# A change to a kernel

A Trainium2 kernel in raw Bass. Each change is traced through the code before it is run; then its result is given, and at the end why.

## The inputs

From the reference program:

~~~python
D_MODEL = 1024
BATCH = 1
SEQ = 256
DEPTH = 1
D_CONV = D_MODEL // 2
D_POOL = D_MODEL // 2
D_SC = D_MODEL // 2
CONV_A_K = 31
SC_K = 3
POOL_WINDOWS = (2, 4, 8, 16)
N_POOL_GROUPS = len(POOL_WINDOWS)
POOL_GROUP_DIM = D_POOL // N_POOL_GROUPS
POOL_OUT_DIM = D_MODEL // N_POOL_GROUPS
MAX_WINDOW = max(POOL_WINDOWS)
N_BRANCH = 3
PROJ_SPLITS = (D_CONV, 2 * D_CONV, 2 * D_CONV + D_POOL, 2 * D_CONV + D_POOL + D_SC,
               2 * D_CONV + D_POOL + 2 * D_SC, 2 * D_CONV + D_POOL + 3 * D_SC)
D_IN_PROJ = 2 * D_CONV + D_POOL + 3 * D_SC + N_BRANCH * D_MODEL
N_MEM = 256
XATTN_HEADS = 4
XATTN_HEAD_DIM = D_MODEL // XATTN_HEADS
MOE_GROUPS = 4
EXPERTS_PER_GROUP = 4
N_EXPERTS = MOE_GROUPS * EXPERTS_PER_GROUP
EXPERT_TOP_K = 2
D_EXPERT = D_MODEL // 4
EPS = 1e-6
DEPTH_2 = 2
N_MIXERS = 2
N_NSA_LAYERS = (DEPTH_2 + 1) // 2
N_DIFF_LAYERS = DEPTH_2 // 2
HEAD_DIM = 64
ROPE_DIM = HEAD_DIM // 4
ROPE_THETA = 500000.0
NSA_HEADS = D_MODEL // HEAD_DIM
def setup_inputs(seed=0):
    out = dict(first_inputs(seed))
    for name, value in second_inputs(seed + 1).items():
        if name != "x":
            out[name + "_2"] = value
    return out
def setup_inputs(seed=0):
    import zlib
    import numpy as np
    out = dict(_drawn_inputs(seed))
    spreads = {}
    factors = {'ln_a_g': 2.955,
     'ln_a_b': 2.871,
     'pool_scale': 4.573,
     'norm_x_g': 8.0,
     'norm_mem_g': 4.842,
     'b_rg': 8.0,
     'b_re': 8.0,
     'norm_f_g': 3.289,
     'ln_mix_g_2': 8.0,
     'ln_mlp_g_2': 2.886,
     'b_ada_2': 2.696,
     'nsa_b_gate_2': 8.0,
     'nsa_q_gain_2': 8.0,
     'nsa_k_gain_2': 8.0,
     'nsa_pe_k_2': 8.0,
     'nsa_pe_v_2': 3.385,
     'diff_q_gain_2': 8.0,
     'diff_k_gain_2': 8.0,
     'diff_lk1_2': 3.752,
     'diff_lq2_2': 8.0,
     'diff_lk2_2': 8.0,
     'diff_subln_g_2': 172.739}
    for name, (base, spread) in spreads.items():
        noise = np.random.default_rng([zlib.crc32(name.encode()), seed]).standard_normal(out[name].shape)
        drawn = base * np.exp(spread * noise) if base else spread * noise
        out[name] = __import__('jax').numpy.asarray(drawn.astype(out[name].dtype))
    for name, factor in factors.items():
        out[name] = (out[name] * factor).astype(out[name].dtype)
    return out
~~~

## The kernel

This version passes the check below. Parts that the changes do not touch are left out, as marked.

~~~python
from contextlib import ExitStack
import numpy as np
import concourse.bass as bass
from concourse import mybir
F32 = mybir.dt.float32
F32R = mybir.dt.float32r
BF16 = mybir.dt.bfloat16
I32 = mybir.dt.int32
ALU = mybir.AluOpType
ACT = mybir.ActivationFunctionType
AXX = mybir.AxisListType.X
P = 128
T = 256
D = 1024
KB = D // P
EPS = 1e-6
RAW = 6
SPL = 4
PE_W = 2048
BANKS = 4
# ... lines 21 to 24 left out
HID = 256
# ... lines 26 to 36 left out
LOOP_STEPS, LOOP_TRIPS = 4, 3
# ... lines 38 to 95 left out
def VEC_SOURCES(a):
    def rows(v):
        return v.rearrange("(b f) -> b f", f=P)
    src = {"mix_g": rows(a["norm_mix_g"][0]), "conv_b": rows(a["conv_a_b"][0]), "ln_g": rows(a["ln_a_g"][0]),
           "ln_b": rows(a["ln_a_b"][0]), "pool_s": rows(a["pool_scale"][0]), "x_g": rows(a["norm_x_g"][0]),
           "mem_g": rows(a["norm_mem_g"][0]), "ffn_g": rows(a["norm_ffn_g"][0]), "f_g": rows(a["norm_f_g"]),
           "mix2_g": a["ln_mix_g_2"].rearrange("l (b f) -> (l b) f", f=P),
           "mlp2_g": a["ln_mlp_g_2"].rearrange("l (b f) -> (l b) f", f=P),
           "conv_c": a["conv_c_w"][0].rearrange("k (b f) -> (k b) f", f=P), "cond": rows(a["c_2"][0]),
           "subln": a["diff_subln_g_2"]}
    out = [(VEC[n], s) for n, s in src.items()]
    out.append((P, a["conv_a_w"][0].rearrange("k (b f) -> (k b) f", f=P)))
    out.append((2 * P, a["b_ada_2"].rearrange("l (b f) -> (l b) f", f=P)))
    out.append((2 * P + 96, a["nsa_pe_k_2"][0].rearrange("(j l) d -> j (l d)", l=2)))
    out.append((2 * P + 112, a["nsa_pe_v_2"][0].rearrange("(j l) d -> j (l d)", l=2)))
    return out
GAIN_ROWS = [("q_gain", "nsa_q_gain_2"), ("k_gain", "nsa_k_gain_2"), ("dq_gain", "diff_q_gain_2"), ("dk_gain", "diff_k_gain_2")]
N_VEC_DMA = 18
# ... lines 114 to 127 left out
class Chain:
    def __init__(self, eng, sem, turn):
        self.eng, self.sem, self.turn, self.n = eng, sem, turn, 0
    def did(self, ins):
        ins.then_inc(self.sem, 1)
        self.n += 1
    def settle(self):
        self.eng.wait_ge(self.sem, self.turn.at("chain", self.n))
def panel_plan(a):
    def cols(w, n0, n=HID):
        return w[:, n0:n0 + n].rearrange("(k p) n -> p k n", p=P)
    def rows(w, r0, n=HID):
# ... lines 140 to 160 left out
    moe = [gate(0), up(0)]
# ... lines 162 to 178 left out
    add("d_k", [cols(d_in, D + i * HID) for i in range(4)])
    add("d_v", [cols(d_in, 2 * D + i * HID) for i in range(4)])
    add("d_o", [cols(a["diff_w_out_2"][0], i * HID) for i in range(4)])
    add("mlp1", mlp(1))
# ... lines 183 to 189 stand in the diff
                    ("moe_head", 1), ("moe_up0", 1), ("router", 1), ("moe", 53), ("f_stat", 1), ("n_stat", 1), ("n_q", 3), ("n_rot0", 1), ("n_q3", 1), ("n_rot1", 1), ("n_ks", 1), ("n_rot2", 1), ("n_kw", 1),
                    ("n_rot3", 1), ("n_kc", 1), ("n_rot4", 1), ("n_rot5", 1), ("n_sums", 1), ("n_gate", 1), ("cmp_hid_k", 1),
# ... lines 192 to 201 left out
def program(nc, a, out):
    plan, PN = panel_plan(a)
    FL, FL_N = fill_plan()
    ctx = ExitStack()
    with ctx:
        def sb(name, shape, dt=F32):
            return ctx.enter_context(nc.sbuf_tensor(name, shape, dt))
        sems = {}
        SHARED = {"squared": (4, ("x", "ffn", "f", "m0", "d", "m1")), "summed": (1, ("x", "ffn", "n", "f", "m0", "d", "m1")),
# ... lines 211 to 217 stand in the diff
        def shared(name):
            tag, _, what = name.partition("_")
            if tag in SPLITS and what in ("hi", "ready"):
# ... lines 221 to 225 left out
        def sig(name, n):
            return S(name), n + shared(name)[1]
        def S(name):
            name = shared(name)[0]
            if name not in sems:
                sems[name] = ctx.enter_context(nc.semaphore(name))
            return sems[name]
        w_hi = [sb(f"w_hi{i}", [P, PE_W], F32R) for i in range(SPL)]
        with ExitStack() as landing:
            raw = [landing.enter_context(nc.sbuf_tensor(f"raw{i}", [P, PE_W], F32)) for i in range(RAW)]
        w_lo = [sb(f"w_lo{i}", [P, PE_W], F32R) for i in range(RAW)]
        x_t = sb("x_t", [P, KB, T])
        h_hi_all = sb("h_hi", [P, KB, T + 2], F32R)
        h_lo_all = sb("h_lo", [P, KB, T + 2], F32R)
        h_hi, h_lo = h_hi_all[:, :, 0:T], h_lo_all[:, :, 0:T]
# ... lines 241 to 246 left out
        ident, ones = const["ident"], const["ones"]
        ident_b = sb("ident_b", [P, P], BF16)
        causal_b = sb("causal_b", [P, P], BF16)
        cmp_b = sb("cmp_b", [P, 32], BF16)
        zero_b = sb("zero_b", [1, 512], BF16)
        vec_in = sb("vec_in", [P, 3, P])
# ... lines 253 to 258 stand in the diff
        f_gain2 = sb("f_gain2", [P, KB])
        router_w = sb("router_w", [P, KB, 20])
        router_b = sb("router_b", [P, 20])
        gate_w = sb("gate_w", [P, KB, 48])
# ... lines 263 to 271 left out
        NBLK = 66
        arena = sb("arena", [P, NBLK * T])
        def blk(i, n=1):
            return arena[:, i * T:(i + n) * T].rearrange("p (b t) -> p b t", b=n)
# ... lines 276 to 278 left out
        acc = [ctx.enter_context(nc.psum_tensor(f"acc{i}", [P, 512], F32)) for i in range(4)]
        def bank(f):
            return ring[:, (f % BANKS) * 512:(f % BANKS + 1) * 512]
# ... lines 282 to 284 left out
        def vcol(name, i=0):
            return vec[:, 0, VEC[name] + i:VEC[name] + i + 1]
        X_IN, M_IN, SQ = 0, 8, 16
        GATES, MEM_T, KEYS, A_PAD, SIG, CX, CB, MERGED = 0, 24, 32, 40, 45, 49, 53, 57
# ... lines 289 to 292 left out
        SQX, Q, X_P, X_PT = 40, 48, 0, 4
# ... lines 294 to 338 left out
        lam = sb("lam", [P, 4])
# ... lines 340 to 345 left out
        ROW_STEPS = (0, 1, 4, 5)
# ... lines 347 to 350 left out
        def moe_fill(e):
            rows = 2 * sum(s < e - 1 for s in ROW_STEPS)
# ... lines 353 to 371 left out
        def loads(sp, turn):
            sp.dma_start(const["ident"][:], a["k_ident"]).then_inc(S("ident_landed"), 16)
            x_rows = a["x"][0].rearrange("(t p) n -> p t n", p=P)
            for t in range(2):
                sp.dma_start(flat(0, t * D, D), x_rows[:, t, :]).then_inc(S(f"x_landed{t}"), 16)
# ... lines 377 to 389 stand in the diff
            _, k, n = plan[p].shape
            sp.dma_start(raw[p % RAW][:, 0:k * n].rearrange("p (k n) -> p k n", k=k), plan[p])\
              .then_inc(S(f"raw_landed{p % RAW}"), 16)
        LIMIT = len(plan)
        def drained_wait(eng, f):
            eng.wait_ge(S(f"drained{f % BANKS}"), f // BANKS + 1)
        block = ctx.enter_context(nc.Block())
        @block.sync
# ... lines 398 to 404 stand in the diff
            for n in range(4):
                c, t = divmod(n, 2)
                drained_wait(sp, FL["out_t"] + n)
                sp.dma_start(out[0][t * P:(t + 1) * P, c * 512:(c + 1) * 512], flat(0, n * 512, 512))\
                  .then_inc(S("stored"), 16)
            sp.wait_ge(S("stored"), 64)
        @block.gpsimd
        def _(pool):
            nc.gpsimd.memset(eps[:], EPS).then_inc(S("pads"), 1)
# ... lines 414 to 540 left out
        def _(pe):
            turn = Turn()
            use = {"acc": 0}
            def mm(dst, lhs, rhs, start, stop, **kw):
                return nc.tensor.matmul(dst, lhs, rhs, start=start, stop=stop, **kw)
            def open_fill(f):
                if f >= BANKS:
                    pe.wait_ge(S(f"drained{f % BANKS}"), turn.at("bank", f // BANKS))
            def keep_busy(f, n):
                open_fill(f)
                for _ in range(n):
                    mm(bank(f)[:, 0:T], ident[:], ident[:].unsqueeze(1).to_broadcast([P, 2, P]), True, True)
            def open_panel(p):
                pe.wait_ge(S("panel_split"), turn.at("panel", p + 1))
# ... lines 555 to 570 left out
            def linear_first(panels, f, ready):
                for i in range(len(panels)):
                    open_panel(panels[i])
                    open_fill(f + i)
                for k in range(KB):
                    ready(k)
                    for i, p in enumerate(panels):
                        wh = w_hi[p % SPL][:].rearrange("p (k n) -> p k n", k=KB)
                        wl = w_lo[p % RAW][:].rearrange("p (k n) -> p k n", k=KB)
                        for b in range(2):
                            o, c = bank(f + i)[:, b * T:(b + 1) * T], slice(b * P, (b + 1) * P)
                            mm(o, wh[:, k, c], h_hi[:, k, :], k == 0 and b == 0, False, skip_group_check=True)
                            mm(o, wh[:, k, c], h_lo[:, k, :], False, False, skip_group_check=True)
                            last = mm(o, wl[:, k, c], h_hi[:, k, :], False, k == KB - 1, skip_group_check=True)
                        if k == KB - 1:
                            last.then_inc(S("panel_done"), 1)
            def raw_first(tag, p, dst, sums):
                open_panel(p)
                wh = w_hi[p % SPL][:].rearrange("p (k n) -> p k n", k=KB)
                wl = w_lo[p % RAW][:].rearrange("p (k n) -> p k n", k=KB)
                n = T if tag in ("x", "ffn") else T + 2
                for k in range(KB):
                    pe.wait_ge(*sig(tag + "_raw_ready", k + 1))
                    hi, lo = h_hi_all[:, k, 0:n], h_lo_all[:, k, 0:n]
# ... lines 595 to 606 left out
            def raw_next(tag, p, dst):
                open_panel(p)
                wh = w_hi[p % SPL][:].rearrange("p (k n) -> p k n", k=KB)
                wl = w_lo[p % RAW][:].rearrange("p (k n) -> p k n", k=KB)
                n = T if tag in ("x", "ffn") else T + 2
                for k in range(KB):
                    hi, lo = h_hi_all[:, k, 0:n], h_lo_all[:, k, 0:n]
# ... lines 614 to 622 left out
            def first_blocks(p, f, blocks, ready):
# ... lines 624 to 626 left out
                wh = w_hi[p % SPL][:].rearrange("p (k n) -> p k n", k=KB)
                wl = w_lo[p % RAW][:].rearrange("p (k n) -> p k n", k=KB)
# ... lines 629 to 637 left out
            def linear_last(tag, p, f):
                open_panel(p)
                open_fill(f)
                wh = w_hi[p % SPL][:].rearrange("p (k n) -> p k n", k=KB)
                wl = w_lo[p % RAW][:].rearrange("p (k n) -> p k n", k=KB)
# ... lines 643 to 649 left out
            def linear_rows(p, f, dst=None, halves=False):
                open_panel(p)
                wh = w_hi[p % SPL][:].rearrange("p (k n) -> p k n", k=KB)
                wl = w_lo[p % RAW][:].rearrange("p (k n) -> p k n", k=KB)
# ... lines 654 to 665 left out
                last.then_inc(S("panel_done"), 1)
            def h_ready(sem):
                def ready(k):
                    if k % 2 == 0:
                        pe.wait_ge(*sig(sem, k // 2 + 1))
                return ready
            def block_ready(sem):
# ... lines 673 to 678 stand in the diff
                for i in range(together if split is not None else 0, FL_N[name]):
                    if raw and i == FL_N[name] - 1:
                        linear_last(norm, PN[name] + i, FL[name] + i)
                    else:
                        linear(PN[name] + i, FL[name] + i, KB, 2, lambda k: h_hi[:, k, :], lambda k: h_lo[:, k, :],
                               ready if i == 0 else None)
            def stat_sums(tag):
# ... lines 686 to 691 left out
                mm(bank(f)[:, 0:T], ones[:], sq[:, 7], False, True).then_inc(S(tag + "_summed"), 1)
            def stats(tag, src, sem, n=KB):
                f = FL[tag + "_stat"]
                open_fill(f)
                for k in range(n):
                    if n < KB and k == 0:
                        pe.wait_ge(S(sem), 1)
                    elif n == KB and k % 2 == 0:
                        pe.wait_ge(*sig(sem, k // 2 + 1))
                    last = mm(bank(f)[:, 0:T], ones[:], src(k), k == 0, k == n - 1)
                last.then_inc(S(tag + "_summed"), 1)
            pe.wait_ge(S("ident_landed"), 16)
            def turn_rows(dst, at0, sem):
                for i in range(4):
                    for b in range(2):
                        for t in range(2):
                            src = arena[:, at0 + t * D + (2 * i + b) * P:at0 + t * D + (2 * i + b + 1) * P]
                            last = nc.tensor.transpose(dst(i)[:, b * T + t * P:b * T + (t + 1) * P], src, ident[:])
                    last.then_inc(S(sem), 1)
            keep_busy(FL["x_t"], 4)
# ... lines 712 to 733 stand in the diff
            for i in range(FL_N["gates"] - 1):
                linear(PN["gates"] + i, FL["gates"] + i, KB, 2, lambda k: h_hi[:, k, :], lambda k: h_lo[:, k, :])
# ... lines 736 to 1072 left out
            def n_values(u):
# ... lines 1074 to 1085 left out
                if br == 1:
# ... lines 1087 to 1090 left out
                    last.then_inc(S("n_o_done"), 1)
            for u in range(HEADS):
                if u + 2 < HEADS:
# ... lines 1094 to 1100 stand in the diff
                    turn_three(acc[2 + o], n_p(u, o)).then_inc(S("n_turned"), 1)
                if u > 0:
# ... lines 1103 to 1111 left out
            def mlp(l):
                name = f"mlp{l}"
                hi, lo = (lambda k: h_hi[:, k, :]), (lambda k: h_lo[:, k, :])
# ... lines 1115 to 1149 left out
            rotate_d(7)
            head_sums("d_sums", [(4 * (x // 2) + g, x) for x in range(4) for g in range(4)],
# ... lines 1152 to 1158 stand in the diff
            linear_rows(PN["d_v"] + 2, d_v_fill(2), halves=True)
            def last_values(steps):
# ... lines 1161 to 1163 left out
                wh = w_hi[p % SPL][:].rearrange("p (k n) -> p k n", k=KB)
                wl = w_lo[p % RAW][:].rearrange("p (k n) -> p k n", k=KB)
# ... lines 1166 to 1182 left out
            def d_values(h):
# ... lines 1184 to 1192 left out
                mm(dst[:, P:T], v[:, 1], d_pt(h)[:, T:T + P], False, True).then_inc(S("d_o_done"), 1)
            for h in range(DIFF_HEADS):
# ... lines 1195 to 1198 left out
                sem = ("d_pt_even", "d_pt_odd")[h % 2]
                if h >= 2:
                    pe.wait_ge(S(sem), h // 2)
                if h == 0:
# ... lines 1203 to 1209 stand in the diff
                    if h < 3:
                        last_values(range(2 * h + 10, 2 * h + 12))
                    else:
                        busy_turn(h + 1, 1)
            def s_sums(name, pairs):
                return head_sums(name, [(j, x) for j in pairs for x in range(2)], lambda j, i: blk(SQX + 2 * j, 2)[:, i],
                                 lambda j: pe.wait_ge(S("s_squared"), j + 1), "sum_heads")
            s_sums("s_sums", (0, 1, 2)).then_inc(S("summed_s_sums"), 1)
# ... lines 1218 to 1224 stand in the diff
            spread_pairs((0, 1, 2))
            keep_busy(FL["d_o"], 4)
# ... lines 1227 to 1247 left out
        def _(act):
            turn = Turn()
            made = {"hi": 0}
            def func(dst, src, fn, **kw):
                return nc.scalar.activation(dst, src, fn, **kw)
            def ahead(p):
                while made["hi"] < min(p + SPL, LIMIT):
                    q = made["hi"]
                    r = q // RAW + 1
                    act.wait_ge(S(f"raw_landed{q % RAW}"), 16 * r if turn.reg is None
                                else turn.reg * (16 * turn.step["panel"] // RAW) + 16 * r)
                    if q >= SPL:
                        act.wait_ge(S("panel_done"), turn.at("panel", q - SPL + 1))
                    n = plan[q].shape[1] * plan[q].shape[2]
                    func(w_hi[q % SPL][:, 0:n], raw[q % RAW][:, 0:n], ACT.Copy).then_inc(S("hi_made"), 1)
                    made["hi"] += 1
# ... lines 1264 to 1268 left out
            def squares_of(tag, src, sq, ready, before=None):
                for j in range(KB // 2):
                    if before is not None and j < KB // 2:
                        ahead(before + j)
                    ready(j)
                    func(sq[:, 2 * j:2 * j + 2], src[:, 2 * j:2 * j + 2], ACT.Square).then_inc(S(tag + "_squared"), 1)
                func(note[:, 15:16], ones[:, 0:1], ACT.Sqrt)
# ... lines 1276 to 1313 left out
            def root_of(f, n, rows=P):
                func(norm[0:rows, 1, :], bank(f)[0:rows, 0:T], ACT.Sqrt, scale=1.0 / n, bias=eps[0:rows])\
                    .then_inc(S(f"drained{f % BANKS}"), 1)
            def root(tag, n=D):
# ... lines 1318 to 1324 stand in the diff
                act.wait_ge(S(f"x_landed{t}"), 16)
                last = func(blk(SQ + 4 * t, 4), flat(0, t * D, D).rearrange("p (b t) -> p b t", b=4), ACT.Square, accum_out=stat[:, t:t + 1])
            last.then_inc(S("early_steps"), 1)
            act.wait_ge(S("early_steps"), 1)
# ... lines 1329 to 1343 stand in the diff
                take("c_b", i, blk(CB, 4)[:, 2 * i:2 * i + 2])
            act.wait_ge(S("pads"), 5)
# ... lines 1346 to 1350 left out
            def mem_high(pairs):
                for j in pairs:
                    act.wait_ge(S("mem_scaled"), j + 1)
                    if j < 3:
                        act.wait_ge(*sig("gates_input_used", 2 * j + 2))
                    func(h_hi[:, 2 * j:2 * j + 2, :], blk(MEM_T, 8)[:, 2 * j:2 * j + 2], ACT.Copy).then_inc(S("mem_hi"), 1)
# ... lines 1357 to 1401 left out
            def x_exp(h):
                f = s_fill(h)
                act.wait_ge(S("x_max"), h + 1)
                for t in range(2):
                    last = func(blk(X_P + 2 * (h % 2), 2)[:, t], bank(f)[:, t * T:(t + 1) * T], ACT.Exp,
                                bias=stat[:, 4 * h + t:4 * h + t + 1], accum_out=stat[:, 4 * h + 2 + t:4 * h + 3 + t])
# ... lines 1408 to 1431 left out
            raw_act("ffn", lambda j: drained_wait(act, FL["x_o"] + j), lambda b: vcol("ffn_g", b), before=PN["x_o"])
            high_parts("ffn", h_hi, blk(SQX, 8), None,
                       lambda b: act.wait_ge(*sig("moe_input_used", b + 1)) if b < KB - 1 else act.wait_ge(S("panel_done"), PN["moe"] + 1))
# ... lines 1435 to 1438 left out
            func(note[:, 13:14], ones[:, 0:1], ACT.Exp)
            act.wait_ge(S("group_logits"), 1)
            func(route[:, :, 24:28], route[:, :, 20:24], ACT.Exp).then_inc(S("group_exp"), 1)
# ... lines 1442 to 1447 stand in the diff
                func(hid(e % 2), bank(f)[:], ACT.Silu).then_inc(S(f"drained{f % BANKS}"), 1)
# ... lines 1449 to 1452 left out
            def take_rows(g):
                for i in range(2):
                    f = rows_fill(g) + i
                    act.wait_ge(S("gates_spread"), 2 * g + i + 1)
                    func(flat(GATE_ROWS, (2 * g + i) * 512, 512), bank(f)[:], ACT.Copy).then_inc(S(f"drained{f % BANKS}"), 1)
# ... lines 1458 to 1525 left out
            def compressed(i, name, dst):
# ... lines 1527 to 1531 left out
                func(dst, src if i == 0 else src.rearrange("p (g n) -> p g n", g=4), ACT.Silu,
                     bias=hid_b[:, i:i + 1]).then_inc(S(f"drained{f % BANKS}"), 1)
# ... lines 1534 to 1550 left out
            func(hid_v.rearrange("p (g n) -> p g n", g=4)[:, :, NC:16], const["cmp_mask"][:, 31:32].unsqueeze(1).to_broadcast([P, 4, 1]),
                 ACT.Copy, scale=0.0).then_inc(S("cmp_padded"), 1)
# ... lines 1553 to 1558 left out
            def both_exp(f, dst, at):
                for o in range(2):
                    p = dst(o)
                    func(p[:, 0:P], bank(f + o)[:, 0:P], ACT.Exp, bias=stat[:, at + 2 * o:at + 2 * o + 1],
                         accum_out=stat[:, at + 4 + 2 * o:at + 5 + 2 * o])
# ... lines 1564 to 1570 stand in the diff
            def out_hi(k):
                act.wait_ge(S("n_o_done"), 2 * k + 2)
                func(h_hi[:, 2 * k:2 * k + 2, :], acc[k % 2][:].rearrange("p (b t) -> p b t", b=2), ACT.Copy).then_inc(S("no_hi"), 1)
            n_exp(0)
            n_exp(1)
            ahead(PN["n_vw"])
            act.wait_ge(S("panel_done"), PN["n_vw"] + 1)
            func(blk(N_VW, 2), acc[1][:].rearrange("p (b t) -> p b t", b=2), ACT.Copy)
            act.wait_ge(S("cmp_turned"), 1)
            func(pt_cmp[:, :, 0:P], acc[2][:].rearrange("p (g t) -> p g t", g=4), ACT.Copy).then_inc(S("cmp_pt_even"), 1)
            for u in range(HEADS):
                act.wait_ge(S("n_turned"), 2 * u + 1)
                func(n_pt(u, 0), acc[2][:, 0:3 * P], ACT.Copy).then_inc(S("n_pt_even"), 1)
# ... lines 1584 to 1588 left out
            def mlp(l, before, last_norm=False):
# ... lines 1590 to 1593 left out
                def chunk_act(c, p):
                    if c < 2:
                        act.wait_ge(*sig(f"m{l}_raw_taken", c + 1))
                        for b in range(2):
                            last = func(hid(c)[:, b * T:(b + 1) * T], hid(c)[:, b * T:(b + 1) * T], ACT.Relu,
                                        bias=raw_shift[:, c, b:b + 1])
# ... lines 1600 to 1628 left out
            for j in range(8):
# ... lines 1630 to 1638 left out
                func(blk(D_Q + 2 * j, 2), bank(f)[:].rearrange("p (b t) -> p b t", b=2), ACT.Identity,
                     scale=k_scaled[:, j // 4:j // 4 + 1]).then_inc(S("d_evicted"), 1)
# ... lines 1641 to 1643 left out
            def take_v(i):
# ... lines 1645 to 1649 left out
                if i == 3:
                    func(vals, acc[1][:].rearrange("p (t n) -> p t n", t=2), ACT.Copy).then_inc(S("d_o_out"), 1)
                elif i == 2:
                    for t in range(2):
                        func(vals[:, t], bank(f + t)[:, 0:T], ACT.Copy).then_inc(S(f"drained{(f + t) % BANKS}"), 1)
                else:
                    func(vals, bank(f)[:].rearrange("p (t n) -> p t n", t=2), ACT.Copy).then_inc(S(f"drained{f % BANKS}"), 1)
# ... lines 1657 to 1659 left out
            act.dma_start(flat(D_HEADS, 0, 2 * P), a["k_spread_heads"]).then_inc(S("s_table_landed"), 16)
            take_v(1)
            act.wait_ge(S("lam_dots"), 1)
# ... lines 1663 to 1669 stand in the diff
            def d_out(k):
                act.wait_ge(S("d_o_done"), 2 * k + 2)
                o = acc[k % 2][:].rearrange("p (b t) -> p b t", b=2)
                func(blk(SQX + 2 * k, 2), o, ACT.Square).then_inc(S("s_squared"), 1)
                func(blk(D_Q + 2 * k, 2), o, ACT.Copy).then_inc(S("d_o_out"), 1)
            d_exp(0)
            d_exp(1)
            for h in range(DIFF_HEADS):
                if h % 2 == 0:
                    act.wait_ge(S("d_turned"), h + 1)
                    func(d_pt(h), acc[2][:, 0:3 * P], ACT.Copy).then_inc(S("d_pt_even"), 1)
# ... lines 1681 to 1706 left out
        def _(dve):
            turn = Turn()
            chain = Chain(dve, S("dve_chain"), turn)
            made = {"lo": 0}
            tt, ts, stt = nc.vector.tensor_tensor, nc.vector.tensor_scalar, nc.vector.scalar_tensor_tensor
            def ahead(p):
                while made["lo"] < min(p + SPL, LIMIT):
                    q = made["lo"]
                    dve.wait_ge(S("hi_made"), turn.at("panel", q + 1))
                    n = plan[q].shape[1] * plan[q].shape[2]
                    tt(w_lo[q % RAW][:, 0:n], raw[q % RAW][:, 0:n], w_hi[q % SPL][:, 0:n].bitcast(F32), ALU.subtract)\
                        .then_inc(S("panel_split"), 1)
                    made["lo"] += 1
            def done(name, i):
                p = PN[name] + i
                ahead(p)
                dve.wait_ge(S("panel_done"), turn.at("panel", p + 1))
            def drains(ins, f):
                ins.then_inc(S(f"drained{f % BANKS}"), 1)
            def inverse(tag):
                drained_wait(dve, FL[tag + "_stat"])
                chain.did(nc.vector.reciprocal(norm[:, 2, :], norm[:, 1, :]))
            def sums_wait(stage, k, p):
                if k < 3:
# ... lines 1731 to 1744 stand in the diff
                chain.settle()
                def low(b):
                    dve.wait_ge(*sig(tag + "_hi", b + 1))
                    if shift is None:
                        last = tt(h_lo[:, b, :], blk(mid, 8)[:, b], h_hi[:, b, :].bitcast(F32), ALU.subtract)
                    else:
                        last = stt(h_lo[:, b, :], blk(mid, 8)[:, b], shift(b), h_hi[:, b, :].bitcast(F32), ALU.add, ALU.subtract)
                    last.then_inc(S(tag + "_ready"), 1)
                for b in range(KB):
# ... lines 1754 to 1759 stand in the diff
                low(KB - 2)
                low(KB - 1)
            def raw_low(tag, blocks, gain, shifts=None):
# ... lines 1763 to 1769 left out
            def raw_take(tag, n, p, src, dst, fills=None, add=False):
                dve.wait_ge(S("panel_done"), p + 1)
# ... lines 1772 to 1791 left out
            def lows(src, hi, lo, sem_hi, sem_ready, shift=None, nb=KB):
                for j in range(nb // 2):
                    s = slice(2 * j, 2 * j + 2)
                    dve.wait_ge(*sig(sem_hi, j + 1))
                    if shift is None:
                        tt(lo[:, s, :], src[:, s], hi[:, s, :].bitcast(F32), ALU.subtract).then_inc(S(sem_ready), 1)
# ... lines 1798 to 1801 left out
            for i in range(4):
                f = FL["x_t"] + i
                dve.wait_ge(S("x_turned"), i + 1)
                drains(nc.vector.tensor_copy(x_t[:, 2 * i:2 * i + 2, :].rearrange("p b t -> p (b t)"), bank(f)[:]), f)
            dve.wait_ge(S("early_steps"), 2)
            chain.did(nc.vector.reciprocal(stat[:, 2:4], stat[:, 2:4]))
            chain.settle()
# ... lines 1809 to 1827 stand in the diff
                done("a_val", i)
# ... lines 1829 to 1836 stand in the diff
                drained_wait(dve, FL["c_x"] + i)
                drains(tt(c_pad[:, 2 * i:2 * i + 2, 2:2 + T], bank(f)[:].rearrange("p (b t) -> p b t", b=2),
                          blk(CX, 4)[:, 2 * i:2 * i + 2], ALU.mult), f)
            drained_wait(dve, FL["a_val"] + 1)
# ... lines 1841 to 2031 left out
            R = lambda i, n: route[:, :, i:i + n]
# ... lines 2033 to 2042 left out
            part = R(72, 16).rearrange("p t (g e) -> p t g e", g=4)
# ... lines 2044 to 2067 left out
            def ada(l, n):
                g = 32 * l + n
                land = g // 2 + 1
                dve.wait_ge(S(f"ada_landed{n % 2}"), 16 * land if turn.reg is None
                            else turn.reg * (16 * LOOP_STEPS) + 16 * land)
                k = n % KB
                if g >= 1:
                    dve.wait_ge(S("ada_used"), turn.at("piece", g))
                piece, so_far, done_at = flat(ADA_RAW, (n % 2) * ADA_W, ADA_W), flat(ADA, 0, ADA_W), flat(ADA, ADA_W, ADA_W)
                if k == 0:
                    last = ts(so_far, piece, cond[:, k:k + 1], None, ALU.mult)
                else:
                    last = stt(done_at if k == KB - 1 else so_far, piece, cond[:, k:k + 1], so_far, ALU.mult, ALU.add)
                last.then_inc(S("ada_used"), 1)
# ... lines 2082 to 2091 left out
            def expert_act(e, p):
# ... lines 2093 to 2095 left out
                row = flat(GATE_ROWS, row_at(e), T).unsqueeze(1).to_broadcast([P, 2, T])
# ... lines 2097 to 2103 left out
            def expert_lo(e):
                dve.wait_ge(S("act_hi"), turn.at("step", e + 1))
                s = slice(2 * (e % 2), 2 * (e % 2) + 2)
                tt(e_lo[:, s, :].rearrange("p b t -> p (b t)"), hid(2 + e % 2),
                   e_hi[:, s, :].rearrange("p b t -> p (b t)").bitcast(F32), ALU.subtract).then_inc(S("act_split"), 1)
            def expert_step(e):
# ... lines 2110 to 2116 left out
                for n in pieces[-1:]:
                    ada(0, n)
# ... lines 2119 to 2133 stand in the diff
            def modulation(l):
                drained_wait(dve, mod_fill(l, TURNS - 1))
                chain.did(tt(mods[:, l, :], mods[:, l, :], vec[:, 2, 48 * l:48 * l + 48], ALU.add))
# ... lines 2137 to 2141 left out
            for k in range(4):
                sums_wait(0, k, PN["moe"] + 3 * EXPERTS - 1)
# ... lines 2144 to 2194 left out
            def norm_n(j):
                dve.wait_ge(S("spread_n_spread"), N_ORDER.index(j) + 1)
                scale = n_spread_bank(j).rearrange("p (b t) -> p b t", b=2)
# ... lines 2198 to 2243 left out
            def both_max(f, at, sem):
                nc.vector.tensor_reduce(stat[:, at:at + 4:2], two_banks(f, 0, P), AXX, ALU.max, negate=True)
# ... lines 2246 to 2252 stand in the diff
            z = route[:, :, 0:HEADS]
            f = FL["cmp_score"]
# ... lines 2255 to 2259 left out
            drains(last, f)
# ... lines 2261 to 2264 left out
            drains(nc.vector.tensor_copy(blk(V_CMP)[:, 0], bank(f)[:, 0:T]), f)
# ... lines 2266 to 2313 left out
            def mlp(l, before):
# ... lines 2315 to 2321 left out
                def chunk_lo(c):
                    dve.wait_ge(S("chunk_hi"), turn.at("step", CHUNKS * l + c + 1))
                    s = slice(2 * (c % 2), 2 * (c % 2) + 2)
                    tt(e_lo[:, s, :].rearrange("p b t -> p (b t)"), hid(2 + c % 2),
                       e_hi[:, s, :].rearrange("p b t -> p (b t)").bitcast(F32), ALU.subtract).then_inc(S("chunk_split"), 1)
# ... lines 2327 to 2342 left out
                chunk_lo(0)
                ahead(PN[name])
# ... lines 2345 to 2353 stand in the diff
                ahead(PN[name] + 3)
                for c in range(1, CHUNKS - 1):
# ... lines 2356 to 2393 left out
            nc.vector.reciprocal(norm[:, 2, :], norm[:, 1, :]).then_inc(S("d_inverse"), 1)
            dve.wait_ge(S("d_roped"), 8)
            for k, j in enumerate(D_ORDER):
                view = blk(D_Q + 2 * j, 2)
                dve.wait_ge(S("spread_d"), j + 1)
                last = tt(view, view, d_spread_bank(j).rearrange("p (b t) -> p b t", b=2), ALU.mult)
# ... lines 2400 to 2406 stand in the diff
                for i in range(2):
                    drained_wait(dve, d_s_fill(h) + i)
                z = stat[:, at + 4:at + 8]
# ... lines 2410 to 2418 left out
                last.then_inc(S("d_probs"), 1)
# ... lines 2420 to 2485 left out
~~~

## The check

Each version is built for the chip and then run in the instruction-level simulator with its race detector on. The run must end, and the outputs must be finite and agree with the reference within bounds. A version can fail by a data race, a semaphore race, a deadlock, NaN or inf, wrong values, a read of memory that it has not written, or a refusal by the build. The simulator fills memory that was never written with NaN and refuses most reads of bytes that still belong to an earlier tile.

## Change 1, to the kernel above

~~~diff
--- before.py
+++ after.py
@@ -183,7 +183,7 @@
     return plan, first
 def fill_plan():
     first, count, at = {}, {}, 0
-    for name, n in (("x_t", 4), ("a_gate", 2), ("a_val", 2), ("mem_stat", 1),
+    for name, n in (("x_t", 4), ("mix_gain", 1), ("a_gate", 2), ("a_val", 2),
                     ("c_x", 2), ("c_c", 2), ("c_b", 2), ("u_pool", 2), ("gates", 12), ("x_k", 4), ("x_v", 1), ("ln_stat", 1), ("x_v1", 1), ("lv_stat", 1),
                     ("x_v2", 2), ("c_out", 4), ("a_out", 4), ("w_o", 4), ("x_stat", 1),
                     ("x_q", 2), ("x_s0", 1), ("x_q2", 1), ("x_s1", 1), ("x_t0", 1), ("x_q3", 1), ("x_att", 2 * X_HEADS - 3), ("x_o", 4), ("ffn_stat", 1),
@@ -211,7 +211,7 @@
                   "scaled": (KB, ("ffn", "n", "m0", "d", "m1")), "hi": (KB, ("ffn", "n", "m0", "d", "m1")),
                   "ready": (KB, ("ffn", "n", "m0", "d", "m1")), "raw_hi": (KB, ("x", "ffn", "m0", "d", "m1")),
                   "raw_ready": (KB, ("x", "ffn", "m0", "d", "m1")), "raw_taken": (2, ("m0", "d", "m1")),
-                  "exp": (1, ("group", "expert", "cmp", "lam")), "silu": (1, ("moe", "cmp")), "inverse": (1, ("n", "d", "s")),
+                  "exp": (1, ("group", "expert", "cmp", "lam")), "silu": (1, ("moe", "cmp")), "table_landed": (16, ("d", "s")), "probs": (16, ("n", "d")), "scored": (16, ("n", "d")), "max": (16, ("n", "d")), "inverse": (1, ("n", "d", "s")),
                   "folded": (3, ("x", "ffn", "m0", "d", "m1")),
                   "input_used": (KB - 1, ("gates", "x", "ffn", "moe", "m0", "d", "m1"))}
         SPLITS = ("mem", "merged", "xo", "no", "so")
@@ -253,6 +253,7 @@
         vec = sb("vec", [P, 3, P])
         norm = sb("norm", [P, 3, T])
         stat = sb("stat", [P, 64])
+        mix_gain = sb("mix_gain", [P, KB])
         note = sb("note", [P, 16])
         eps = sb("eps", [P, 1])
         eps_2 = sb("eps_2", [P, 1])
@@ -377,13 +378,14 @@
             load_panel(sp, turn, 0)
             vec_loads(sp, VEC_SOURCES(a)[9:])
             load_panel(sp, turn, 1)
-            sp.wait_ge(S("vecs_landed"), 16 * N_VEC_DMA)
+            sp.wait_ge(S("vecs_landed"), 16 * (N_VEC_DMA - 1))
+            load_panel(sp, turn, 2)
             m_rows = a["mem"][0].rearrange("(t p) n -> p t n", p=P)
             sp.dma_start(arena[:, 2048:4096].rearrange("p (t n) -> p t n", t=2), m_rows).then_inc(S("mem_landed"), 16)
-        def vec_loads(eng, sources):
+        def vec_loads(eng, sources, sem="vecs_landed"):
             for row, src in sources:
                 part, at = divmod(row, P)
-                eng.dma_start(vec_in[at:at + src.shape[0], part, 0:src.shape[1]], src).then_inc(S("vecs_landed"), 16)
+                eng.dma_start(vec_in[at:at + src.shape[0], part, 0:src.shape[1]], src).then_inc(S(sem), 16)
         def load_panel(sp, turn, p):
             if p >= RAW:
                 sp.wait_ge(S("panel_done"), turn.at("panel", p - RAW + 1))
@@ -398,7 +400,7 @@
         def _(sp):
             turn = Turn()
             loads(sp, turn)
-            p = 2
+            p = 3
             while p < len(plan):
                 load_panel(sp, turn, p)
                 p += 1
@@ -673,6 +675,21 @@
                 def ready(k):
                     pe.wait_ge(*sig(sem, k + 1))
                 return ready
+            def two_halves(p, f):
+                open_fill(f)
+                wh = w_hi[p % SPL][:].rearrange("p (k n) -> p k n", k=KB)
+                wl = w_lo[p % RAW][:].rearrange("p (k n) -> p k n", k=KB)
+                for b in range(2):
+                    if b == 0:
+                        pe.wait_ge(S("first_half_split"), 1)
+                    else:
+                        open_panel(p)
+                    o, c = bank(f)[:, b * T:(b + 1) * T], slice(b * P, (b + 1) * P)
+                    for k in range(KB):
+                        mm(o, wh[:, k, c], h_hi[:, k, :], k == 0, False)
+                        mm(o, wh[:, k, c], h_lo[:, k, :], False, False)
+                        last = mm(o, wl[:, k, c], h_hi[:, k, :], False, k == KB - 1)
+                last.then_inc(S("panel_done"), 1)
             def full(name, ready=None, norm=None, split=None, together=2, raw=False):
                 if split is not None:
                     linear_first([PN[name] + i for i in range(together)], FL[name], block_ready(split))
@@ -712,22 +729,27 @@
             for t in range(2):
                 pe.wait_ge(S(f"x_landed{t}"), 16)
             turn_rows(lambda i: bank(FL["x_t"] + i), 0, "x_turned")
+            pe.wait_ge(S("mix_gain_landed"), 16)
+            open_fill(FL["mix_gain"])
+            nc.tensor.transpose(bank(FL["mix_gain"])[:, 0:KB], vec_in[0:KB, 0, :], ident[0:KB, 0:KB]).then_inc(S("mix_gain_turned"), 1)
             pe.wait_ge(S("ones_landed"), 16)
-            keep_busy(FL["a_gate"], 5)
+            keep_busy(FL["a_gate"], 4)
             pe.wait_ge(S("mix_diagonal"), 1)
             for t in range(2):
-                mm(acc[0][:, t * P:(t + 1) * P], ones[:], blk(MEM_T)[:, 0, t * P:(t + 1) * P], True, True)
-            pe.wait_ge(S("vecs_landed"), 16 * N_VEC_DMA)
+                last = mm(acc[0][:, t * P:(t + 1) * P], ones[:], blk(MEM_T)[:, 0, t * P:(t + 1) * P], True, True)
+            last.then_inc(S("mix_spread"), 1)
+            keep_busy(FL["a_gate"], 2)
+            pe.wait_ge(S("vecs_landed"), 16 * (N_VEC_DMA - 1))
             pe.wait_ge(S("gains_landed"), 16 * 2 * len(GAIN_ROWS))
             for i, n in enumerate(VEC_PARTS):
                 last = nc.tensor.transpose(acc[1][:, i * P:i * P + n], vec_in[0:n, i, :], ident[0:n, 0:n])
             last.then_inc(S("vecs_turned"), 1)
-            keep_busy(FL["a_gate"], 8)
-            full("a_gate", split="mix_ready", together=1)
-            pe.wait_ge(S("mem_landed"), 16)
+            keep_busy(FL["a_gate"], 4)
+            linear_first([PN["a_gate"]], FL["a_gate"], block_ready("mix_ready"))
+            two_halves(PN["a_gate"] + 1, FL["a_gate"] + 1)
+            pe.wait_ge(S("mem_rows"), 2)
             turn_rows(lambda i: acc[i], 2048, "mem_turned")
             full("a_val")
-            stats("mem", lambda k: blk(SQ + k)[:, 0], "mem_squared")
             for name in ("c_x", "c_c", "c_b", "u_pool"):
                 full(name)
             pe.wait_ge(S("consts_landed"), 16 * N_CONST_DMA)
@@ -1094,7 +1116,7 @@
                     n_scores(u + 2)
                 if u == HEADS - 2:
                     first_blocks(PN["n_o"], FL["n_o"], range(0, 3), pairs_ready("no_ready"))
-                pe.wait_ge(S("n_probs"), u + 1)
+                pe.wait_ge(*sig("n_probs", u + 1))
                 for o, sem in ((0, "n_pt_even"), (1, "n_pt_odd")):
                     if u > 0:
                         pe.wait_ge(S(sem), u)
@@ -1152,7 +1174,7 @@
                       lambda j, i: blk(D_SQ + 2 * j, 2)[:, i], lambda j: pe.wait_ge(S("d_evicted"), j + 1) if j < 2 else drained_wait(pe, d_qk_fill(j)), "sum_rows")\
                 .then_inc(S("summed_d_sums"), 1)
             linear_rows(PN["d_v"] + 1, d_v_fill(1))
-            pe.wait_ge(S("d_table_landed"), 16)
+            pe.wait_ge(*sig("d_table_landed", 16))
             pe.wait_ge(*sig("d_inverse", 1))
             head_spread(None, (0, 1, 2, 3), D_SPREAD, d_spread_bank, "spread_d")
             head_spread(FL["d_spread"], (4, 5, 6, 7), D_SPREAD, d_spread_bank, "spread_d")
@@ -1203,7 +1225,7 @@
                     last_values(range(6, 12))
                 if h == DIFF_HEADS - 2:
                     busy_turn(h, 3)
-                pe.wait_ge(S("d_probs"), h + 1)
+                pe.wait_ge(*sig("d_probs", h + 1))
                 turn_three(acc[2 + h % 2], d_p(h, 0)).then_inc(S("d_turned"), 1)
                 if h > 0:
                     d_values(h - 1)
@@ -1218,7 +1240,7 @@
             d_values(DIFF_HEADS - 1)
             keep_busy(FL["s_spread"], 2)
             s_sums("s_sums3", (3,)).then_inc(S("summed_s_sums"), 1)
-            pe.wait_ge(S("s_table_landed"), 16)
+            pe.wait_ge(*sig("s_table_landed", 16))
             def spread_pairs(pairs):
                 head_spread(FL["s_spread"], pairs, D_HEADS, lambda j: bank(FL["s_spread"] + j), "spread_s_spread")
             pe.wait_ge(*sig("s_inverse", 1))
@@ -1318,7 +1340,8 @@
                 act.wait_ge(*sig(tag + "_summed", 1))
                 root_of(FL[tag + "_stat"], n)
             act.dma_start(const["ones"][:], a["k_ones"]).then_inc(S("ones_landed"), 16)
-            vec_loads(act, VEC_SOURCES(a)[:9])
+            vec_loads(act, VEC_SOURCES(a)[:1], "mix_gain_landed")
+            vec_loads(act, VEC_SOURCES(a)[1:9])
             act.wait_ge(S("pads"), 1)
             func(note[:, 14:15], eps[:], ACT.Sqrt)
             for t in range(2):
@@ -1329,15 +1352,25 @@
             func(stat[:, 2:4], stat[:, 0:2], ACT.Sqrt, scale=1.0 / D, bias=eps[:]).then_inc(S("early_steps"), 1)
             ahead(1 - SPL)
             high_parts("mix", h_hi, blk(SQ, 8))
-            ahead(2 - SPL)
+            act.wait_ge(S("raw_landed1"), 16)
+            for b, sem in ((0, "first_half_hi"), (1, "hi_made")):
+                c = slice(b * P, (b + 1) * P)
+                func(w_hi[1][:].rearrange("p (k n) -> p k n", k=KB)[:, :, c], raw[1][:].rearrange("p (k n) -> p k n", k=KB)[:, :, c],
+                     ACT.Copy).then_inc(S(sem), 1)
+            made["hi"] += 1
+            act.wait_ge(S("mix_ready"), KB)
+            act.wait_ge(S("mem_landed"), 16)
+            for t in range(2):
+                last = func(blk(SQ + 4 * t, 4), arena[:, 2048 + t * D:2048 + (t + 1) * D].rearrange("p (b t) -> p b t", b=4),
+                            ACT.Square, accum_out=stat[:, 4 + t:5 + t])
+            last.then_inc(S("mem_squared"), 1)
+            act.wait_ge(S("mem_squared"), 1)
+            func(stat[:, 6:8], stat[:, 4:6], ACT.Sqrt, scale=1.0 / D, bias=eps[:]).then_inc(S("mem_squared"), 1)
             ahead(0)
             for i in range(2):
                 take("a_gate", i, blk(SIG, 4)[:, 2 * i:2 * i + 2], ACT.Sigmoid)
             ahead(PN["a_val"])
-            act.wait_ge(S("mix_ready"), KB)
-            squares_of("mem", blk(MEM_T, 8), blk(SQ, 8), lambda j: act.wait_ge(S("early_steps"), 3 + j))
             ahead(PN["a_val"] + 1)
-            root("mem")
             for i in range(2):
                 take("c_x", i, blk(CX, 4)[:, 2 * i:2 * i + 2])
             for i in range(2):
@@ -1442,6 +1475,7 @@
             act.wait_ge(S("expert_logits"), 1)
             func(route[:, :, 36:40], route[:, :, 32:36], ACT.Exp).then_inc(S("expert_exp"), 1)
             func(cond[:], vec[:, 0, VEC["cond"]:VEC["cond"] + KB], ACT.Silu).then_inc(S("cond_made"), 1)
+            ahead(PN["moe"] + 1)
             def expert_silu(e, p):
                 f = moe_fill(e)
                 act.wait_ge(S("panel_done"), turn.at("panel", p + 1))
@@ -1564,7 +1598,7 @@
                     func(p[:, P:3 * P], bank(f + o)[:, P:3 * P], ACT.Exp, bias=stat[:, at + 2 * o + 1:at + 2 * o + 2],
                          accum_out=stat[:, at + 5 + 2 * o:at + 6 + 2 * o]).then_inc(S(f"drained{(f + o) % BANKS}"), 1)
             def n_exp(u):
-                act.wait_ge(S("n_max"), u + 1)
+                act.wait_ge(*sig("n_max", u + 1))
                 if u >= 2:
                     act.wait_ge(S("n_turned"), 2 * (u - 1))
                 both_exp(n_s_fill(u), lambda o: n_p(u, o), 8 * (u % 4))
@@ -1663,7 +1697,7 @@
             func(lam[:, 0:2], lam[:, 0:2], ACT.Exp).then_inc(S("lam_exp"), 1)
             take_v(2)
             def d_exp(h):
-                act.wait_ge(S("d_max"), h + 1)
+                act.wait_ge(*sig("d_max", h + 1))
                 if h >= 2:
                     act.wait_ge(S("d_turned"), h - 1)
                 both_exp(d_s_fill(h), lambda i: d_p(h, i), 8 * (h % 4))
@@ -1731,14 +1765,7 @@
                     dve.wait_ge(S("bank_summed"), 3 * stage + k + 1)
                 else:
                     dve.wait_ge(S("panel_done"), p + 1)
-            def scaled(tag, src, dst, gain, nb=KB):
-                inverse(tag)
-                chain.settle()
-                for b in range(nb):
-                    last = stt(dst(b), src(b), gain(b), norm[:, 2, :], ALU.mult, ALU.mult)
-                    if b % 2:
-                        last.then_inc(S(tag + "_scaled"), 1)
-            def split_norm(tag, gain, shift=None, mid=SQX, row=None):
+            def split_norm(tag, gain, shift=None, mid=SQX, row=None, behind_two=None):
                 if row is None:
                     row = 2
                     inverse(tag)
@@ -1754,6 +1781,8 @@
                     stt(blk(mid, 8)[:, b], x_t[:, b, :], gain(b), norm[:, row, :], ALU.mult, ALU.mult)\
                         .then_inc(S(tag + "_scaled"), 1)
                     if b == 1:
+                        if behind_two is not None:
+                            behind_two()
                         low(0)
                     elif b > 2:
                         low(b - 2)
@@ -1809,19 +1838,35 @@
             dve.wait_ge(S("ident_landed"), 16)
             tt(blk(MEM_T).rearrange("p b (t n) -> p (b t) n", t=2), ident[:].unsqueeze(1).to_broadcast([P, 2, P]),
                stat[:, 2:4].unsqueeze(2).to_broadcast([P, 2, P]), ALU.mult).then_inc(S("mix_diagonal"), 1)
-            ahead(1 - SPL)
+            dve.wait_ge(S("mix_gain_turned"), 1)
+            drains(nc.vector.tensor_copy(mix_gain[:], bank(FL["mix_gain"])[:, 0:KB]), FL["mix_gain"])
+            dve.wait_ge(S("mix_spread"), 1)
+            chain.did(nc.vector.tensor_copy(norm[:, 2, :], acc[0][:, 0:T]))
+            drained_wait(dve, FL["x_t"] + 3)
+            drained_wait(dve, FL["mix_gain"])
+            split_norm("mix", lambda b: mix_gain[:, b:b + 1], mid=SQ, row=2, behind_two=lambda: ahead(1 - SPL))
+            for b, sem, split in ((0, "first_half_hi", "first_half_split"), (1, "hi_made", "panel_split")):
+                c = slice(b * P, (b + 1) * P)
+                dve.wait_ge(S(sem), b + 1)
+                tt(w_lo[1][:].rearrange("p (k n) -> p k n", k=KB)[:, :, c], raw[1][:].rearrange("p (k n) -> p k n", k=KB)[:, :, c],
+                   w_hi[1][:].bitcast(F32).rearrange("p (k n) -> p k n", k=KB)[:, :, c], ALU.subtract).then_inc(S(split), 1)
+            made["lo"] += 1
             dve.wait_ge(S("vecs_turned"), 1)
             for i, n in enumerate(VEC_PARTS):
                 last = nc.vector.tensor_copy(vec[:, i, 0:n], acc[1][:, i * P:i * P + n])
             chain.did(last)
-            chain.did(nc.vector.tensor_copy(norm[:, 2, :], acc[0][:, 0:T]))
-            drained_wait(dve, FL["x_t"] + 3)
-            split_norm("mix", lambda b: vcol("mix_g", b), mid=SQ, row=2)
+            dve.wait_ge(S("mem_squared"), 2)
+            chain.did(nc.vector.reciprocal(stat[:, 6:8], stat[:, 6:8]))
+            chain.settle()
+            for t in range(2):
+                rows = arena[:, 2048 + t * D:2048 + (t + 1) * D]
+                ts(rows, rows, stat[:, 6 + t:7 + t], None, ALU.mult).then_inc(S("mem_rows"), 1)
             ahead(0)
             for i in range(4):
                 dve.wait_ge(S("mem_turned"), i + 1)
-                nc.vector.tensor_copy(blk(MEM_T, 8)[:, 2 * i:2 * i + 2].rearrange("p b t -> p (b t)"), acc[i][:])\
-                    .then_inc(S("early_steps"), 1)
+                for b in range(2):
+                    last = ts(blk(MEM_T + 2 * i + b)[:, 0], acc[i][:, b * T:(b + 1) * T], vcol("mem_g", 2 * i + b), None, ALU.mult)
+                last.then_inc(S("mem_scaled"), 1)
             dve.wait_ge(S("pads"), 5)
             for i in range(2):
                 f = FL["a_val"] + i
@@ -1829,8 +1874,6 @@
                 drained_wait(dve, FL["a_gate"] + i)
                 drains(tt(a_pad[:, 2 * i:2 * i + 2, 30:30 + T], bank(f)[:].rearrange("p (b t) -> p b t", b=2),
                           blk(SIG, 4)[:, 2 * i:2 * i + 2], ALU.mult), f)
-            dve.wait_ge(S("early_steps"), 6)
-            scaled("mem", lambda b: blk(MEM_T + b)[:, 0], lambda b: blk(MEM_T + b)[:, 0], lambda b: vcol("mem_g", b))
             for i in range(2):
                 f = FL["c_c"] + i
                 done("c_c", i)
@@ -2119,15 +2162,15 @@
                 expert_lo(e + 1)
                 mod_take(0, e)
                 ahead(p + 3)
+            ahead(PN["moe"] + 1)
             dve.wait_ge(S("cond_made"), 1)
-            for n in range(2):
-                ada(0, n)
+            ada(0, 0)
             row_wait(0)
             drained_wait(dve, up_fill(0))
             row = flat(GATE_ROWS, row_at(0), T).unsqueeze(1).to_broadcast([P, 2, T])
             act0 = hid(2).rearrange("p (b t) -> p b t", b=2)
             tt(act0, act0, row, ALU.mult).then_inc(S("act_made"), 1)
-            ahead(PN["moe"] + 1)
+            ada(0, 1)
             expert_lo(0)
             for e in range(EXPERTS - 1):
                 expert_step(e)
@@ -2246,7 +2289,7 @@
                 nc.vector.tensor_reduce(stat[:, at + 1:at + 4:2], two_banks(f, P, 3 * P), AXX, ALU.max, negate=True)\
                     .then_inc(S(sem), 1)
             def n_max(u):
-                dve.wait_ge(S("n_scored"), u + 1)
+                dve.wait_ge(*sig("n_scored", u + 1))
                 both_max(n_s_fill(u), 8 * (u % 4), "n_max")
             chain.did(nc.vector.memset(p_cmp[:, :, :, NC - 1:32], 0.0))
             chain.settle()
@@ -2345,9 +2388,9 @@
                 split_norm(f"m{l}", lambda b: mod_g[:, 8 + b:9 + b], lambda b: mods[:, l, 24 + b:25 + b], row=2)
                 take(1, lambda b: bank(FL[name] + b), (FL[name], FL[name] + 1))
                 ahead(PN[name] + 1)
+                chunk_lo(1)
                 if l == 0:
                     ada(1, 4)
-                chunk_lo(1)
                 ahead(PN[name] + 2)
                 if l == 0:
                     ada(1, 5)
@@ -2400,7 +2443,7 @@
                 if j >= 4:
                     drains(last, FL["d_spread"] + j - 4)
             def d_max(h):
-                dve.wait_ge(S("d_scored"), h + 1)
+                dve.wait_ge(*sig("d_scored", h + 1))
                 both_max(d_s_fill(h), 8 * (h % 4), "d_max")
             def d_norm(h):
                 at = 8 * (h % 4)
~~~

### Trace

**Step 1. Hunks in order.**
- `fill_plan`: `mix_gain` (1 fill) enters after `x_t`; `mem_stat` leaves.
- Shared table: `table_landed`, `probs`, `scored` and `max` become shared, 16 per tag.
- `mix_gain` SBUF tile, [128, 8] fp32.
- Loads: panel 2 loads earlier; `vecs_landed` target is 17 x 16; `vec_loads` takes a semaphore; the panel loop starts at 3.
- PE: `two_halves`, a gain transpose, `mix_spread`, altered `keep_busy` counts, a `mem_rows` wait, `stats("mem")` removed.
- PE waits on `n_probs`, `d_probs` and both tables go through `sig`.
- ACT: gain DMA on its own semaphore; panel 1 copied in halves; memory statistics by `accum_out` into `stat[:, 4:6]`; one `ahead` before the experts; `n_max` and `d_max` waits through `sig`.
- DVE: `scaled` removed, `behind_two` added, gain copy, half splits, memory row scaling, PSUM eviction with gain, `ada` and `ahead` moved, `scored` waits through `sig`, `chunk_lo(1)` moved.

**Step 2. Fill numbering.** Before: `a_gate` 4,5; `a_val` 6,7; `mem_stat` 8; `c_x` 9. After: `mix_gain` 4 (bank 0), `a_gate` 5,6 (banks 1,2), `a_val` 7,8 (banks 3,0), `c_x` 9. Fill 4 opens on `drained0 >= 1` (x_t 0). Its copy raises `drained0` to 2, which opens fill 8. Fills 5, 6 and 7 need count 1 on banks 1, 2 and 3, given by x_t 1 to 3. Every fill has one drain, and numbering from 9 on is unchanged.

**Step 3. Vector loads.** There are 14 entries in `src` plus 4 appended, hence 18. `[:1]` goes to `mix_gain_landed`, leaving 8 on ACT and 9 on SP: 17, matching both waits. The big transpose also reads the gain rows, and PE waited on `mix_gain_landed` earlier. No wait sits at an intermediate multiple, so sharing among the 17 is sound.

**Step 4. Gain transpose.** `vec_in[0:KB, 0, :]` is [8, 128] with `ident[0:KB, 0:KB]`, output [128, 8] fp32 in bank 0. This needs `VEC["mix_g"]` to be row 0; `VEC` is left out, and `mix_g` is merely first in `src`. DVE copies after `mix_gain_turned`, and `drained_wait(dve, FL["mix_gain"])` waits for `drained0 >= 2` before the gain serves as scalar. That covers the stale-scalar warning of the Trainium skill's VectorE page.

**Step 5. Spread and accumulators.** Does DVE read `acc[0]` while PE writes it? PE raises `mix_spread` on the last matmul, then writes bank 1 and `acc[1]`. The next write of `acc[0]` is the memory turn, behind `mem_rows >= 2`. DVE issues those increments after `chain.settle()`, whose count includes the norm copy and the `vec` copies out of `acc[1]`. Ordered. `norm[:, 2, :]` is chained, and `split_norm` settles before use.

**Step 6. Panel 1 in halves.** `hi_made` is 1 after panel 0. ACT's b=0 raises `first_half_hi` to 1; b=1 raises `hi_made` to 2. DVE waits `b + 1`: 1, then 2. `panel_split` is 1 after panel 0, through `behind_two`, then 2. `open_panel(1)` wants 2. Both `made` counters go from 1 to 2.

The `w_lo` buffers are allocated after `raw` is released, so in-place subtraction must be assumed. Half 0 writes columns 0:128 of each k while ACT reads columns 128:256: disjoint bytes. PE reads half 0 of `w_hi[1]` while ACT writes the other columns: disjoint too.

**Step 7. Written bits in `two_halves`.** The b=0 group runs k=0..7 on columns 0:256, then b=1 starts with `k == 0` true. As the PSUM page states, `first_mm` clears bits over the whole bank but not data. The first half is complete by then, so clearing its bits loses nothing. Within a half only the first matmul starts, and the bank belongs to nobody else. `panel_done` rises once, on the last matmul.

**Step 8. Start-up cycle check.** DVE before `split_norm` needs `mix_gain_turned` and `mix_spread`; PE gives both before waiting on `vecs_turned` material. `behind_two` needs `hi_made >= 1`, made by ACT before `high_parts`. ACT then needs `mix_ready` 8, which DVE reaches with only ACT's highs. The memory DMA follows `vecs_landed`, independent of compute. DVE's `mem_squared >= 2` needs ACT alone. PE's `mem_rows` wait comes after both gates. No cycle.

**Step 9. Memory statistics.** Does ACT's square overwrite blocks 16..23 while DVE reads them? `act.wait_ge(S("mix_ready"), KB)` follows all eight lows. The square reads arena 2048:4096 after `mem_landed`; `mem_squared >= 1` precedes the Sqrt, and the second increment lets DVE invert `stat[:, 6:8]`. The chain settles before use as scalar. DVE's in-place row write follows ACT's reads through `mem_squared`. PE transposes after both rows. Eviction multiplies by `mem_g` and raises `mem_scaled` four times, as ACT's `mem_high` expects. The diagonal in block 24 was read before `mem_turned`. The removed `early_steps` 3..6 lose their printed waits too.

**Step 10. Experts.** ACT `ahead(PN["moe"] + 1)` makes panels through moe+4, whose largest wait is `panel_done >= moe + 1`; `high_parts("ffn", ...)` already waited for that. Raw panel moe+4 needs only `panel_done >= moe - 1`. DVE's earlier `ahead` waits on `hi_made` moe+5, issued by ACT directly after `cond_made`, so no printed wait points back. `ada(0, 1)` keeps its order; GpSimd's order among ada loads is left out. `chunk_lo(1)` only moves before an independent product.

**Step 11. Shared semaphores.** `NSA_HEADS` is 1024/64 = 16, and `n_probs`, `n_scored` and `n_max` are waited to u+1, final value 16. The d waits become 17 and up; increments use `S`, which maps to the shared name. The d phase follows the n phase through full data dependences.

**Step 12. Tables.** Could `s_table_landed` increments satisfy PE's d wait at 16? ACT issues the s table before `take_v(1)`; PE waits for d after `linear_rows(PN["d_v"] + 1, ...)`. The DMA page warns about two DMAs in flight on one semaphore. Safety needs the d table to have landed, in an ordered way, before that issue. The d issue and the three lines before the s DMA are left out. No printed line closes this, nor shows both in flight. It stays the largest open risk.

**Step 13. Weighing.** Early-phase counts, banks and hazards close on printed lines. The riskiest new access is the half-panel read of `w_hi[1]`, closed by `pe.wait_ge(S("first_half_split"), 1)`. The remaining doubt is a semaphore race on `table_landed`, possible but not shown. The forecast is a pass, with C as the alternative.

Verdict before the run: it passes the check (chance of passing: 62 in 100).

### Result

The version failed with a semaphore race.

~~~text
SemaphoreRace: PE (I-9510) waits for semaphore $204 norm_table_landed >= 16, which can be met by Activation (I-12872) (incremented it to 16) and also by Activation (I-12928) (incremented it to 32): on hardware the wait may pass after either.
~~~

## Trying a fix

Step 12 found it: PE's `norm_table_landed >= 16`, meant for the d table (I-12872, to 16), can also be met by the s table (I-12928, to 32). Nothing orders the s increments after that wait or the d increments. ACT must see 16 before its s DMA.

~~~diff
--- before.py
+++ after.py
@@ -1692,4 +1692,5 @@
             row_root("d_sums", HD)
             act.wait_ge(S("summed_d_sums"), 1)
+            act.wait_ge(*sig("d_table_landed", 16))
             act.dma_start(flat(D_HEADS, 0, 2 * P), a["k_spread_heads"]).then_inc(S("s_table_landed"), 16)
             take_v(1)
~~~

With the added wait, the s increments come after all 16 d increments, so neither PE's nor ACT's wait for 16 can count them. The sharing stays and no semaphore is added. ACT likely issues the d table earlier, so its wait needs only that DMA and closes no cycle. The shared `probs`, `scored` and `max` counts are ordered by the n-to-d dependences. A second fault hidden by this message remains the main risk. Chance of passing: 85 in 100.

The patched version passed the check.

The run confirms that ordering the s DMA after the d table's landing is enough; the patched version was not run on a chip. The patch cures the fault and keeps every shared name. It gives up any overlap of the two table DMAs. Taking `table_landed` out of the shared table would also remove this race. The message shows that ACT issues both table DMAs. The line where it issues the d table, and part of the n-to-d order, are left out.

## Why change 1 failed

For a wait for at least a count, an increment that it does not count is safe when ordered after the wait, or after the increments that the wait does count. The s increments had neither order. Before the change `d_table_landed` and `s_table_landed` were separate semaphores, so the s DMA could not raise the count that PE's first table wait reads.

The Trainium skill's DMA page says two DMAs in flight on one semaphore let a wait pass before the first has fully landed, since the second's engine completions fill the count. Whether both are ever in flight here rests on lines left out, among them the first issue. If they are, PE could read a part-landed table on a chip (not run). If the first has always landed by then, only the checker objects.

The trace in hindsight. Step 12 reached the right place and asked the right question: whether the d table had landed, in an ordered way, before the s issue. What it left open was the answer. ACT issues the s DMA before `take_v(1)`, and PE's d wait follows `linear_rows(PN["d_v"] + 1, d_v_fill(1))`, so no printed line makes the issue wait for PE to pass it, and none shows ACT waiting for the d landing. The message shows that the left-out lines supply neither order. Step 13 then called this "possible but not shown" and forecast a pass.

Step 11 closed the other shared names with "full data dependences" and quoted none. The patched version keeps them, so the conclusion held, but the argument was thin.

To carry over. When two DMA completions are merged onto one counting semaphore and a wait takes the first one's count alone, check that the second DMA's issue is ordered after the consumer's wait on the first, or after the first DMA's full landing; coming after the first DMA's issue is not enough.
